# A change to a kernel

A Trainium2 kernel in raw Bass. Each change is traced through the code before it is run; then its result is given, and at the end why.

## The inputs

From the reference program:

~~~python
D_MODEL = 1024
BATCH = 1
SEQ = 256
DEPTH = 2
HEAD_DIM = 64
MLA_HEADS = D_MODEL // 2 // HEAD_DIM
MLA_NOPE = 64
MLA_ROPE = 32
MLA_QK = MLA_NOPE + MLA_ROPE
MLA_V = HEAD_DIM
Q_LORA = 3 * D_MODEL // 8
KV_LORA = D_MODEL // 4
ROPE_THETA = 10000.0
Q_BLOCK = 128
DIL_HEADS = D_MODEL // 2 // HEAD_DIM
DIL_HD = HEAD_DIM
DIL_PATTERNS = ((128, 1), (512, 4), (2048, 16))
DIL_Q_BLOCK = 64
N_BUCKETS = 32
MAX_DIST = 1024
MIX_WIDTH = MLA_HEADS * MLA_V + DIL_HEADS * DIL_HD
IN_SPLITS = (Q_LORA, KV_LORA, MLA_ROPE, DIL_HEADS * DIL_HD, DIL_HEADS * DIL_HD, DIL_HEADS * DIL_HD)
IN_WIDTH = sum(IN_SPLITS)
D_FF = 2816
CONV_W = 3
EPS = 1e-6
GRID_W = 64
CTX_LEN = 256
ATTN_W = D_MODEL // 2
N_Q_HEADS = ATTN_W // HEAD_DIM
N_KV_HEADS = max(1, N_Q_HEADS // 4)
GQA_GROUP = N_Q_HEADS // N_KV_HEADS
KV_W = N_KV_HEADS * HEAD_DIM
ROPE_AXIS_DIM = HEAD_DIM // 2
FOURIER_W = D_MODEL // 4
FOURIER_GROUPS = 4
FOURIER_GROUP_DIM = FOURIER_W // FOURIER_GROUPS
HYENA_BANDS = 16
def setup_inputs(seed=0):
    out = dict(first_inputs(seed))
    for name, value in second_inputs(seed + 1).items():
        if name != "x":
            out[name + "_2"] = value
    return out
def setup_inputs(seed=0):
    import zlib
    import numpy as np
    out = dict(_drawn_inputs(seed))
    spreads = {}
    factors = {'attn_norm': 7.655,
     'g_cq': 8.0,
     'g_ckv': 8.0,
     'g_mla_q': 8.0,
     'g_mla_k': 8.0,
     'g_dil_q': 8.0,
     'g_dil_k': 8.0,
     'conv_b': 5.238,
     'g_pre_mix_2': 3.54,
     'g_post_mix_2': 16.594,
     'g_post_ffn_2': 20.339,
     'g_q_2': 8.0,
     'g_k_2': 8.0,
     'b_hy_conv_2': 30.431,
     'hy_b1_2': 6.263,
     'hy_fr1_2': 8.0,
     'hy_b2_2': 4.174,
     'hy_fr2_2': 8.0,
     'b_ffn_conv_2': 7.129,
     'g_pre_ffn_2': 3.62}
    for name, (base, spread) in spreads.items():
        noise = np.random.default_rng([zlib.crc32(name.encode()), seed]).standard_normal(out[name].shape)
        drawn = base * np.exp(spread * noise) if base else spread * noise
        out[name] = jnp.asarray(drawn.astype(out[name].dtype))
    for name, factor in factors.items():
        out[name] = (out[name] * factor).astype(out[name].dtype)
    return out
~~~

## The kernel

This version passes the check below. Parts that the changes do not touch are left out, as marked.

~~~python
from contextlib import ExitStack
import numpy as np
import concourse.bass as bass
from concourse import mybir
F32 = mybir.dt.float32
I32 = mybir.dt.int32
FR = mybir.dt.float32r
ALU = mybir.AluOpType
ACT = mybir.ActivationFunctionType
AX_X = mybir.AxisListType.X
P = 128
SEQ, D, L = 256, 1024, 2
KD = D // P
NT = SEQ // P
HEADS, HD, MQK, ROPE = 8, 64, 96, 32
# ... lines 16 to 28 left out
SLOTS = 4
CH = 2048
TOEP = 384
PIECES = 3
# ... lines 33 to 39 left out
COL = {}
_at = 0
for _n, _r in COLS:
    COL[_n] = _at
    _at += _r
NCOLS = _at
NGRP = (NCOLS + P - 1) // P
def constants():
# ... lines 48 to 77 left out
    hot = np.zeros((33, 512))
    hot[buck, np.arange(512)] = 1.0
    cnt = (n <= 64) * 1 + ((n % 4 == 0) & (n <= 256)) * 1 + ((n % 16 == 0) & (n <= 1024)) * 1
    hot[32] = np.where(cnt > 0, np.log(np.maximum(cnt, 1)), -1e30)
# ... lines 82 to 89 left out
def build(nc, A, out, known):
# ... lines 91 to 93 left out
    def sem(name):
        return ctx.enter_context(nc.semaphore(name))
    with ctx:
        ring = sb("ring", [P, SLOTS, CH])
        xs = sb("xs", [P, 4, D])
# ... lines 99 to 102 left out
        colp = sb("colp", [P, NGRP * P])
        ident = sb("ident", [P, P])
# ... lines 105 to 115 left out
        eps_col = sb("eps_col", [P, 4])
        root = sb("root", [P, 16])
# ... lines 118 to 121 left out
        csil = sb("csil", [P, 8, 32])
# ... lines 123 to 146 left out
        stage = w_at(8192, NGRP, P)
        toep = w_at(0, HEADS, TOEP)
        rcs = w_at(3072, 2, NT, 16)
# ... lines 150 to 185 left out
        V_full = sem("V_full")
        V_free = sem("V_free")
# ... lines 188 to 192 left out
        cond_silu = sem("cond_silu")
# ... lines 194 to 207 left out
        ident_in = sem("ident_in")
# ... lines 209 to 211 left out
        ones_written = sem("ones_written")
# ... lines 213 to 220 left out
        rows_in = sem("rows_in")
        rows_normalised = sem("rows_normalised")
        silu_done = sem("silu_done")
        sine_arg = sem("sine_arg")
        sine_done = sem("sine_done")
        sum_of_squares = sem("sum_of_squares")
        table_in = sem("table_in")
# ... lines 228 to 234 stand in the diff
               "exp_done": exp_done, "ffn_act": ffn_act, "filter_abs": filter_abs, "filter_ready":
               filter_ready, "gain1_in": gain1_in, "gate_cols": gate_cols, "gate_stored": gate_stored, "gate_in": gate_in, "gqa_heads": gqa_heads,
               "head_squares": head_squares, "hyena_out": hyena_out, "hyena_prod": hyena_prod,
               "hyena_u": hyena_u, "ident_in": ident_in, "latent_norm": latent_norm, "mla_heads":
               mla_heads, "modulation_ready": modulation_ready, "ones_written": ones_written,
               "out_stored": out_stored, "head_sums": head_sums, "probs_ready": probs_ready, "residual_updated":
# ... lines 241 to 248 stand in the diff
        used = sem("chunk_used")
        count = {}
        marks = {}
        def mark(cat, *key, by=1):
            count[cat] = count.get(cat, 0) + by
            marks[(cat,) + key] = count[cat]
            if cat in ("V_free", "S_free"):
                marks[(cat,) + key] = marks[("n", cat[0]) + key] + 1
            return by
        def at(cat, *key):
            return known.get((cat,) + key, 1)
        def bank(kind, *key):
            n = known.get(("n", kind) + key, 0)
            return (PSV if kind == "V" else PSS)[:, n % 4, :]
        gate_dram = nc.dram_tensor("gate_scratch", [L, 32, P], F32, kind="Internal").ap()
        tab_dram = nc.dram_tensor("bias_scratch", [HEADS, 512], F32, kind="Internal").ap()
# ... lines 265 to 273 left out
        def col(name, k, rows=P):
            c = COL[name] + k
            return colp[0:rows, c:c + 1]
# ... lines 277 to 281 left out
        first_piece = {}
# ... lines 283 to 381 left out
        relb = ones33[0:33, 0:HEADS]
        hot = w_at(13568, 512)[0:33, :]
        tabrow = w_at(17792, 512)[0:HEADS, :]
        invf = w_at(14080, 16)
        sarg = view(S2, 0, 2, NT, 16)
# ... lines 387 to 410 left out
        def units_block1():
            u = []
            for h in range(8):
                r = slice(64 * (h % 2), 64 * (h % 2) + 64)
                u.append(dict(scores=[(dT[r, h // 2, t * P:(t + 1) * P], dT[r, 4 + h // 2, :], slice(t * SEQ, (t + 1) * SEQ))
                                      for t in range(NT)],
                              bias=[toep[:, h, P:P + SEQ], toep[:, h, 0:SEQ]], nseg=2, half=True,
                              pv=[(dvh[:, k, h, :], t, k, k) for t in range(NT) for k in range(NT)],
                              dst=(4 + h // 2, slice(SEQ, 512))))
            for h in range(8):
                u.append(dict(scores=[(qkT[0:MQK, h, t * P:(t + 1) * P], qkT[0:MQK, 8 + h, :], slice(t * SEQ, (t + 1) * SEQ))
                                      for t in range(NT)], bias=None, nseg=2, half=False,
                              pv=[(vh[:, k, h, :], t, k, k) for t in range(NT) for k in range(NT)],
                              dst=(h // 2, slice(SEQ, 512))))
            return u
        def units_block2(l):
            u = []
            for t in range(NT):
                for j in range(4):
                    for g in range(2):
                        r = slice(64 * g, 64 * g + 64)
                        u.append(dict(scores=[(bqT[r, j, t * P:(t + 1) * P], bqT[r, 4, :], slice(0, 512))],
                                      bias=None, nseg=1, half=True,
                                      pv=[(bv[:, k, g, :], 0, k, k) for k in range(4)],
                                      dst=(j, slice(t * P, (t + 1) * P))))
            if l == 0:
                for j in range(4):
                    for g in range(2):
                        r = slice(64 * g, 64 * g + 64)
                        u.append(dict(scores=[(bqT[r, j, SEQ + t * P:SEQ + (t + 1) * P], bqT[r, 4, SEQ:512], slice(t * SEQ, (t + 1) * SEQ))
                                              for t in range(NT)], bias=None, nseg=2, half=True,
                                      pv=[(bv[:, 2 + k, g, :], t, k, k) for t in range(NT) for k in range(NT)],
                                      dst=(j, slice(SEQ, 512))))
# ... lines 444 to 450 stand in the diff
                n *= d
            return n
        block = ctx.enter_context(nc.Block())
        @block.tensor
        def _(pe):
# ... lines 456 to 459 left out
            def open_(kind, *key):
                n = nth[kind]
                nth[kind] += 1
                marks[("n", kind) + key] = n
                if n >= 4:
                    pe.wait_ge(FREE[kind], n - 3)
                return (PSV if kind == "V" else PSS)[:, n % 4, :]
            def mm(o, a, b, start=True, stop=True):
                return pe.matmul(o, a, b, start=start, stop=stop, skip_group_check=True)
            def chunk():
# ... lines 470 to 473 left out
                pe.wait_ge(loaded[i % SLOTS], 32 * (i // SLOTS + 1))
# ... lines 475 to 483 left out
            def mm3(o, a, b, start, stop):
                settle(mm(o, a[0], b[0], start, False))
                mm(o, a[0], b[1], False, False)
                return mm(o, a[1], b[0], False, stop)
            def keep_clock(kind, n, width=256):
                b = (PSV if kind == "V" else PSS)[:, nth[kind] % 4, :]
                if n and nth[kind] >= 4:
                    pe.wait_ge(FREE[kind], nth[kind] - 3)
                for _ in range(n):
                    settle(mm(b[:, 0:width], ident[:, :], colp[:, 0:width] if width > P else ident[:, :]))
# ... lines 494 to 501 left out
            def transposes(kind, key, pairs, rows=P):
                b = open_(kind, *key)
                for k, (src, cols) in enumerate(pairs):
                    ins = pe.transpose(b[0:src.shape[-1], cols], src, ident[0:rows, 0:rows])
                    if k < len(pairs) - 1:
                        settle(ins)
                ins.then_inc(FULL[kind], mark(kind + "_full", *key))
# ... lines 509 to 523 left out
            def have_features(ph, tiles, spare=0):
                keep_clock("V", spare)
                pe.wait_ge(feat_split, at("feat_split", ph, tiles[-1]))
# ... lines 527 to 604 left out
            def modulation_step(l, cs, i):
                if i == 0:
                    pe.wait_ge(cond_silu, at("cond_silu", "all"))
# ... lines 608 to 630 left out
            def hyena_filter(l, part):
                ph = ("filter", l)
                hw1, hw2, hw3 = hws[l]
                if part == 0:
                    pe.wait_ge(block2_in, at("block2_in", "all"))
                    mm(open_("V", ph, "h1")[0:64, 0:SEQ], hw1, zt).then_inc(V_full, mark("V_full", ph, "h1"))
                if part == 1:
                    pe.wait_ge(sine_done, at("sine_done", ph, 1))
                    mm(open_("V", ph, "h2")[0:64, 0:SEQ], hw2, h1[0:64, :]).then_inc(V_full, mark("V_full", ph, "h2"))
                if part == 2:
                    pe.wait_ge(sine_done, at("sine_done", ph, 2))
                    for t in range(NT):
                        mm(open_("V", ph, "h3", t), h2[0:64, t * P:(t + 1) * P], hw3).then_inc(V_full, mark("V_full", ph, "h3", t))
                if part == 3:
                    pe.wait_ge(filter_abs, at("filter_abs", ph))
                    accum(open_("V", ph, "hnorm")[:, 0:HYW],
                          [(ones[:, :], habs[:, t, c * HYW:(c + 1) * HYW]) for t in range(NT) for c in range(2)], "V", (ph, "hnorm"))
                if part == 4:
                    pe.wait_ge(filter_ready, at("filter_ready", ph))
                    for f in range(2):
                        b = open_("V", ph, "KF", f)
# ... lines 652 to 654 left out
            def ffn(ph, ntok, tiles, act):
                for j in range(NJ):
                    if ph == ("b1", L - 1) and j in FILTER_AT:
                        hyena_filter(*FILTER_AT[j])
                    for g in range(2):
                        tile_split(ntok, ph, "up", j, g)
                banks = [(t, h, "VS"[t % 2], open_("VS"[t % 2], ph, "down", t, h)) for t in tiles for h in range(2)]
                for (t, h, kind, b), j, w in piece_order(banks, NJ, True):
                    if (t, h) == (0, 0):
                        pe.wait_ge(act_split, at("act_split", ph, j))
                    c, n = slice(t * P, (t + 1) * P), slice(h * 512, (h + 1) * 512)
                    ins = mm3(b[:, :], (hH[:, j % KD, c], hL[:, j % KD, c]), (w[0][:, 0, n], w[1][:, 0, n]), j == 0, j == NJ - 1)
# ... lines 667 to 688 stand in the diff
                        transposes("VS"[t], (ph, "lat", base, t),
                                   [(lat[:, t, off + k * P:off + (k + 1) * P], slice(k * P, k * P + P)) for k in range(kin)])
# ... lines 691 to 702 left out
                if l == 0:
                    pe.wait_ge(table_spread, at("table_spread", "all"))
                    for h in range(HEADS):
                        src = bands[0][:, h, :] if h < 5 else bands[5][:, h - 5, :]
                        ins = mm(open_("VS"[h % 2], "band", h)[:, 0:TOEP], flip, src)
# ... lines 708 to 710 left out
                for t in range(NT):
                    for g in range(2):
                        transposes("VS"[g], (ph, "dT", t, g),
                                   [(dqk[:, t, 8 * g + 2 * k:8 * g + 2 * k + 2, :].rearrange("p a b -> p (a b)"),
                                     slice(k * P, k * P + P)) for k in range(4)])
                def mla_transposes(t):
                    pe.wait_ge(mla_heads, at("mla_heads", ph))
                    for g in range(4):
                        transposes("VS"[g % 2], (ph, "qkT", t, g), [(qk[:, t, 4 * g + k, :], slice(k * P, k * P + P)) for k in range(4)])
# ... lines 720 to 726 left out
                have_features(ph + ("ffn",), range(NT), 4)
                ffn(ph, SEQ, range(NT), act1)
            for l in range(L):
# ... lines 730 to 759 left out
                for s in range(nt // 2):
                    keep_clock("V", 5 if s == 0 else 0)
                    pe.wait_ge(hyena_u, at("hyena_u", ph, s))
                    transposes("V", (ph, "uT", s), [(hy[:, 4 + c, s * SEQ + t * P:s * SEQ + (t + 1) * P],
                                                    slice((2 * t + c) * P, (2 * t + c + 1) * P)) for t in range(NT) for c in range(2)])
                    keep_clock("V", 1)
                    pe.wait_ge(V_free, at("V_free", ph, "uT", s))
                    for f in range(2):
                        b = open_("V", ph, "U", s, f)
# ... lines 769 to 772 left out
                    keep_clock("V", 2)
                    pe.wait_ge(hyena_prod, at("hyena_prod", ph, s))
                    b = open_("V", ph, "y", s)
# ... lines 776 to 780 left out
                keep_clock("V", 5 if last else 0)
                pe.wait_ge(gqa_heads, at("gqa_heads", ph))
                for t in range(4):
                    if t < nt:
                        transposes("V", (ph, "bqT", t), [(bqk[:, t, 2 * k:2 * k + 2, :].rearrange("p a b -> p (a b)"),
                                                          slice(k * P, k * P + P)) for k in range(4)])
                    transposes("S", (ph, "bkT", t), [(bqk[:, t, 8:10, :].rearrange("p a b -> p (a b)"), slice(0, P))])
# ... lines 788 to 793 left out
                    project_split(range(nt), [512] * nt, (ph, "out", c), tail=c == 1)
                to_features(ph + ("ffn",), range(nt), 1, MOD2[l]["ffn"], (9, 0) if last else (9, 0, 0, 3))
# ... lines 796 to 805 stand in the diff
                r = 0
                while r < rows:
# ... lines 808 to 824 stand in the diff
                        sp.wait_ge(used, n)
                    else:
                        sp.wait_ge(piece_split, n)
                v = slot_view(i)
                for (ks, cs, *rows), src in parts:
                    sp.dma_start(v[rows[0] if rows else slice(0, P), ks, cs], src).then_inc(loaded[i % SLOTS], 16)
        def ffn_products(gp, ph, ntok, act):
            def product(j):
                gp.wait_ge(silu_done, at("silu_done", ph, j))
                if j == 0 and ph[0] == "b1":
                    gp.wait_ge(V_free, at("V_free", ph, "out", 1, 1))
                if j == 0 and ph[0] == "b2":
                    gp.wait_ge(residual_updated, at("residual_updated", ph, "mix", ntok // P - 1))
                gp.wait_ge(V_free, at("V_free", ph, "up", j, 1))
                gp.tensor_tensor(act[:, j, 0:ntok], cbuf(2 * j)[:, 0:ntok], cbuf(2 * j + 1)[:, 0:ntok], ALU.mult).then_inc(ffn_act, mark("ffn_act", ph, j))
            def split(j):
# ... lines 841 to 843 left out
                if j >= KD:
                    gp.wait_ge(piece_used, first_piece[ph, "down"] + j - KD + 1)
# ... lines 846 to 856 left out
        def _(gp):
            def load(o, i, cat, *key):
                gp.dma_start(o, i).then_inc(SEM[cat], mark(cat, *key, by=16))
            gp.memset(ones[:, :], 1.0).then_inc(ones_written, mark("ones_written", "all"))
            gp.memset(ones33[:, :], 1.0).then_inc(ones_written, mark("ones_written", "all"))
            for i, n in enumerate((1, HD, MQK)):
                gp.memset(eps_col[:, i:i + 1], n * EPS).then_inc(ones_written, mark("ones_written", "all"))
            gp.memset(csil[:, :, :], 0.0).then_inc(ones_written, mark("ones_written", "all"))
            gp.memset(gmc[:, :, :], 1.0).then_inc(ones_written, mark("ones_written", "all"))
            gp.memset(stage[:, NGRP - 1, :], 0.0).then_inc(ones_written, mark("ones_written", "all"))
            gp.wait_ge(ones_written, at("ones_written", "all"))
# ... lines 868 to 874 left out
            for l in range(L):
                if l:
                    gp.wait_ge(mla_heads, at("mla_heads", ("b1", l - 1)))
# ... lines 878 to 883 left out
                if l == 0:
                    gp.wait_ge(V_free, at("V_free", "table"))
                    load(tab_dram, tabrow, "table_out", "all")
                    gp.wait_ge(table_out, at("table_out", "all"))
                    for h0, h1_ in ((0, 5), (5, 8)):
                        load(bands[h0], bass.AP(tab_dram.tensor, 512 * h0, [[1, P], [512, h1_ - h0], [1, TOEP]]),
                             "table_spread", "all")
                if l == L - 1:
                    gp.wait_ge(V_free, at("V_free", ("b1", l), "out", 1, 1))
                    for f in range(L):
                        for o, i in ((hws[f][0], A["hy_w1_2"][f]), (hws[f][1], A["hy_w2_2"][f]), (hws[f][2], A["hy_w3_2"][f])):
                            load(o, i, "block2_in", "all")
                    load(zt, A["k_zt"], "block2_in", "all")
                    for o, i in ((decay, "k_decay"), (dftF, "k_dftf"), (dftI, "k_dfti"), (foul, "k_foul"), (foud, "k_foud")):
                        load(o, A[i].rearrange("t p n -> p t n"), "block2_in", "all")
                    for t in range(NT):
                        load(xs[:, 2 + t, :], A["ctx_2"][0, t * P:(t + 1) * P, :], "block2_in", "all")
                    for f in range(L):
                        for j, nm in enumerate(("g_q_2", "g_k_2")):
                            load(gq2[:, f, j, :], A[nm][f:f + 1, :].to_broadcast([P, HD]), "block2_in", "all")
                ffn_products(gp, ("b1", l), SEQ, act1)
            for l in range(L):
                ph = ("b2", l)
                sides = 1 if l == L - 1 else 2
# ... lines 908 to 910 left out
                for w, stage_ in enumerate(("mix", "ffn")):
                    if w:
                        gp.wait_ge(residual_updated, at("residual_updated", ph, "mix", 2 * sides - 1))
# ... lines 914 to 916 left out
                ffn_products(gp, ph, SEQ if l == L - 1 else 512, act2)
            gp.wait_ge(residual_updated, at("residual_updated", ("b2", L - 1), "ffn", 1))
            for t in range(NT):
                load(out[0, t * P:(t + 1) * P, :], xs[:, t, :], "out_stored", "all")
            gp.wait_ge(out_stored, at("out_stored", "all"))
# ... lines 922 to 928 stand in the diff
                return 1
            def told(cat, *key):
                by = mark(cat, *key)
                newest[0], newest[1] = SEM[cat], marks[(cat,) + key]
                return by
            def wrap(x, k, r):
# ... lines 935 to 938 left out
                src = x
                for c in (C1, C2, C3):
                    v.scalar_tensor_tensor(r, k, -c, src, ALU.mult, ALU.add).then_inc(vector_step, step())
                    v.wait_ge(vector_step, steps[0])
                    src = r
# ... lines 944 to 957 left out
            def splits_to(q, ahead=PIECES - 1):
                q = same_section(q, min(q + ahead, len(pieces) - 1))
                while split_n[0] <= q:
                    p = split_n[0]
                    split_n[0] += 1
                    raw, hi, lo = piece_views(p)
                    v.wait_ge(piece_high, p + 1)
                    v.tensor_tensor(lo, raw, hi.bitcast(F32), ALU.subtract).then_inc(piece_split, told("piece_split", p))
            def split_out(dst, src, cat, *key):
                k, c = dst
                v.tensor_copy(hH[:, k, c], src).then_inc(vector_step, step())
                v.wait_ge(vector_step, steps[0])
                return v.tensor_tensor(hL[:, k, c], src, hH[:, k, c].bitcast(F32), ALU.subtract).then_inc(SEM[cat], told(cat, *key))
            def to_features(ph, tiles, gain, shift=None, mod=(0, ()), before=None):
                tiles = list(tiles)
                for i in range(len(tiles) + 2):
                    if i < len(tiles):
# ... lines 975 to 977 left out
                        v.wait_ge(root_ready, at("root_ready", ph, t))
# ... lines 979 to 986 stand in the diff
                        t = tiles[i - 1]
# ... lines 988 to 991 left out
                        for k in range(4):
                            o, src = raw_h[:, t % 2, k, :], b[:, k * P:(k + 1) * P]
                            if shift:
                                ins = v.tensor_scalar(o, src, gain(k, t), shift(k, t), ALU.mult, ALU.add)
                            else:
                                ins = v.tensor_scalar(o, src, gain(k, t), None, ALU.mult)
                        ins.then_inc(V_free, told("V_free", ph, "hT", t))
                    if i >= 2:
                        t = tiles[i - 2]
                        c = slice(t * P, (t + 1) * P)
# ... lines 1002 to 1005 left out
            def add_down(ph):
                def add(t):
                    if t >= NT:
                        return
                    for h in range(2):
                        v.wait_ge(FULL["VS"[t]], at("VS"[t] + "_full", ph, "down", t, h))
                        b = bank("VS"[t], ph, "down", t, h)
                        x = xs[:, t, h * 512:(h + 1) * 512]
                        v.tensor_tensor(x, x, b[:, :], ALU.add).then_inc(FREE["VS"[t]], told("VS"[t] + "_free", ph, "down", t, h))
                return add
            def attention(ph, units, l=0, mods={}, heads=None):
                n = len(units) // 2
                for p in range(n + 2):
                    if heads and p in (2, 3):
                        heads(p - 2)
                    for i in (2 * p, 2 * p + 1) if p < n else ():
# ... lines 1022 to 1033 left out
                        else:
                            v.wait_ge(S_full, at("S_full", ph, "score", i))
                            src = bank("S", ph, "score", i)
                            v.tensor_reduce(mx[:, m:m + g], src.rearrange("p (g k) -> p g k", g=g), AX_X, ALU.max, negate=True).then_inc(row_max, told("row_max", ph, i))
# ... lines 1038 to 1080 left out
                v.tensor_copy(mrow[:, :], bank("V", "modrow", l, c)).then_inc(V_free, told("V_free", "modrow", l, c))
            def modulation_col(l, c):
                v.wait_ge(V_full, at("V_full", "modcol", l, c))
                m = COL["b_mod_2"] + 48 * l + 4 * c
                v.tensor_tensor(modc[:, l, :, 4 * c:4 * c + 4], bank("V", "modcol", l, c)[:, 0:8].rearrange("p (m v) -> p v m", v=2),
                                colp[:, m:m + 4].unsqueeze(1).to_broadcast([P, 2, 4]), ALU.add).then_inc(V_free, told("V_free", "modcol", l, c))
            def hyena_filter(l, part):
                ph = ("filter", l)
                if part < 2:
# ... lines 1090 to 1092 left out
                    v.tensor_scalar(ha[0:64, :], bank("V", ph, h)[0:64, 0:SEQ], col(bn, l, 64), col(fn, l, 64),
                                    ALU.add, ALU.mult).then_inc(V_free, told("V_free", ph, h))
                    v.wait_ge(V_free, at("V_free", ph, h))
                    wrap(ha[0:64, :], hk[0:64, :], ha[0:64, :]).then_inc(sine_arg, told("sine_arg", ph, part + 1))
# ... lines 1097 to 1100 left out
                        v.tensor_tensor(hfil[:, t, :], bank("V", ph, "h3", t), decay[:, t, :], ALU.mult).then_inc(V_free, told("V_free", ph, "h3", t))
# ... lines 1102 to 1115 left out
                        v.tensor_copy(KFL[l][:, f_, :, :], bank("V", ph, "KF", f_).rearrange("p (r c) -> p r c", r=2)).then_inc(V_free, told("V_free", ph, "KF", f_))
            def ffn_taps(ph, ntok, wname, l):
                for j in range(NJ):
                    if ph == ("b1", L - 1) and j in FILTER_AT:
                        hyena_filter(*FILTER_AT[j])
                    b, k = [], []
                    for g in range(2):
                        splits_to(first_piece[ph, "up"] + 2 * j + g)
# ... lines 1124 to 1132 left out
                        taps(b[g], cbuf(2 * j + g)[:, 0:ntok], ntok, None, col(wname, l * 132 + 88 + u), False).then_inc(V_free, told("V_free", ph, "up", j, g))
# ... lines 1134 to 1139 left out
                v.tensor_tensor(x1, tmp[0], tmp[1], ALU.subtract).then_inc(vector_step, step())
                return v.tensor_tensor(x2, tmp[2], tmp[3], ALU.add)
# ... lines 1142 to 1149 stand in the diff
                v.wait_ge(rope_in, at("rope_in", "all"))
                v.tensor_copy(posf[:, :], posi[:, :]).then_inc(vector_step, step())
                v.wait_ge(vector_step, steps[0])
                for t in range(NT):
                    v.tensor_scalar(sar2[:, 0, t, :], invf, posf[:, t:t + 1], None, ALU.mult).then_inc(vector_step, step())
                v.wait_ge(vector_step, steps[0])
                f = "p a b -> p (a b)"
                wrap(sar2[:, 0, :, :].rearrange(f), sar3[:, 0, :, :].rearrange(f), sarg[:, 1, :, :].rearrange(f)).then_inc(vector_step, step())
                v.wait_ge(vector_step, steps[0])
                v.tensor_scalar(sarg[:, 0, :, :], sarg[:, 1, :, :], 0.5, None, ALU.mult).then_inc(sine_arg, told("sine_arg", "rope"))
                v.wait_ge(sine_done, at("sine_done", "rope"))
                v.tensor_tensor(rcs[:, 0, :, :], rcs[:, 0, :, :], rcs[:, 0, :, :], ALU.mult).then_inc(vector_step, step())
                v.wait_ge(vector_step, steps[0])
# ... lines 1163 to 1175 stand in the diff
                    b = bank("V", ph, "in", i, 0)
                    v.tensor_copy(o, b[:, :].rearrange("p (h d) -> p h d", h=8)).then_inc(V_free, told("V_free", ph, "in", i, 0))
                splits_to(first_piece[ph, "in", 0] + 3)
# ... lines 1179 to 1184 stand in the diff
                v.tensor_copy(lat[:, 0, QL:QL + KVL], b[:, 0:KVL])
                v.tensor_copy(qk[:, 0, 8:16, 64:96], b[:, KVL:KVL + ROPE].unsqueeze(1).to_broadcast([P, 8, ROPE])).then_inc(V_free, told("V_free", ph, "in", 1, 0))
                splits_to(first_piece[ph, "in", 2])
                v.wait_ge(root_ready, at("root_ready", ph, "lat", 3, 1))
                inverse(rr[:, 8:12], ss[:, 8:12], root[:, 8:12])
# ... lines 1190 to 1205 left out
                splits_to(first_piece[ph, "in", 4], 1)
# ... lines 1207 to 1210 left out
                v.wait_ge(sine_done, at("sine_done", "rope"))
                v.wait_ge(gain1_in, at("gain1_in", l))
                for i, f, o in ((0, 0, 0), (1, 1, 16), (2, 0, 16), (3, 1, 0)):
                    v.tensor_tensor(rtab[:, i, :, :, :], rcs[:, f, :, :].unsqueeze(2).to_broadcast([P, NT, 2, 16]),
# ... lines 1215 to 1218 left out
                if l == 0:
                    for h in range(0, HEADS, 2):
                        v.wait_ge(V_full, at("V_full", "band", h))
                        v.tensor_copy(toep[:, h, :], bank("V", "band", h)[:, 0:TOEP]).then_inc(V_free, told("V_free", "band", h))
# ... lines 1223 to 1255 left out
                        v.tensor_tensor(x, x, b[:, :], ALU.add).then_inc(V_free, told("V_free", ph, "out", c, t))
# ... lines 1257 to 1259 left out
                    v.tensor_tensor(x, x, bank("V", ph, "out", 1, t), ALU.add).then_inc(V_free, told("V_free", ph, "out", 1, t))
# ... lines 1261 to 1264 left out
            for l in range(L):
# ... lines 1266 to 1282 left out
                def post(stage_, tiles):
                    for t in tiles:
# ... lines 1285 to 1289 left out
                        v.tensor_tensor(xs[:, t, :], xs[:, t, :], mixo[:, t, :], ALU.add).then_inc(residual_updated, told("residual_updated", ph, stage_, t))
# ... lines 1291 to 1299 left out
                v.tensor_copy(grow[:, :], bank("V", ph, "gates")[0:32, 0:P]).then_inc(V_free, told("V_free", ph, "gates"))
# ... lines 1301 to 1358 left out
                    v.tensor_copy(uT.rearrange("p t c -> p (t c)"), b[:, :]).then_inc(V_free, told("V_free", ph, "uT", s))
# ... lines 1360 to 1388 left out
                    v.tensor_copy(bqT[:, 0:4, t * P:(t + 1) * P], b[:, :].rearrange("p (k n) -> p k n", k=4)).then_inc(V_free, told("V_free", ph, "bqT", t))
# ... lines 1390 to 1396 left out
                            v.tensor_copy(mixo[:, t, c * 512:(c + 1) * 512], b[:, :]).then_inc(V_free, told("V_free", ph, "out", c, t))
                        if c == 1:
                            post("mix", [t])
                v.wait_ge(residual_updated, at("residual_updated", ph, "mix", nt - 1))
# ... lines 1401 to 1408 left out
                        v.tensor_copy(mixo[:, t, h * 512:(h + 1) * 512], b[:, :]).then_inc(V_free, told("V_free", ph, "down", t, h))
# ... lines 1410 to 1413 left out
        def _(ac):
# ... lines 1415 to 1421 left out
            def splits_to(q, ahead=PIECES - 1):
                q = same_section(q, min(q + ahead, len(pieces) - 1))
                while split_n[0] <= q:
                    p = split_n[0]
                    split_n[0] += 1
                    raw, hi, lo = piece_views(p)
                    i = pieces[p][0]
                    if pieces[p - 1][0] != i or p == 0:
                        ac.wait_ge(loaded[i % SLOTS], 32 * (i // SLOTS + 1))
                    if p >= PIECES:
                        ac.wait_ge(piece_used, p - PIECES + 1)
                    copy(hi, raw).then_inc(piece_high, mark("piece_high", p))
            squared = []
            def sumsq(x, n, c, *key):
# ... lines 1436 to 1441 left out
                ac.activation(ss[:, c:c + 1], ss[:, c:c + 1], ACT.Identity, scale=1.0 / n, bias=eps_col[:, 0:1]).then_inc(root_ready, mark("root_ready", *key))
# ... lines 1443 to 1462 left out
            def attention(ph, units, heads=None):
                n = len(units) // 2
                for p in range(n + 1):
                    if heads and p in (2, 3):
                        heads(p - 2)
                    for i in (2 * p, 2 * p + 1) if p < n else ():
# ... lines 1469 to 1472 left out
                        if u["bias"] is not None:
                            ac.wait_ge(V_free, at("V_free", ph, "score", i))
                            src = probs(i)
                        else:
                            ac.wait_ge(row_max, at("row_max", ph, i))
                            ac.wait_ge(S_full, at("S_full", ph, "score", i))
                            src = bank("S", ph, "score", i)
                        for t in range(g):
                            ins = ac.activation(probs(i)[:, t * w:(t + 1) * w], src[:, t * w:(t + 1) * w], ACT.Exp,
# ... lines 1482 to 1491 left out
            def ffn_centre(ph, ntok, wname, bname, l):
                for j in range(NJ + 1):
                    if ph == ("b1", L - 1) and j - 1 in FILTER_AT:
                        f, part = FILTER_AT[j - 1]
                        if part < 2:
                            ac.wait_ge(sine_arg, at("sine_arg", ("filter", f), part + 1))
                            ac.activation((h1, h2)[part][0:64, :], ha[0:64, :], ACT.Sin).then_inc(sine_done, mark("sine_done", ("filter", f), part + 1))
# ... lines 1499 to 1501 left out
                    if j < NJ:
                        for g in range(2):
                            splits_to(first_piece[ph, "up"] + 2 * j + g)
# ... lines 1505 to 1511 left out
                    if j >= 1:
# ... lines 1513 to 1533 stand in the diff
                    b = bank("S", ph, "in", i, 1)
                    copy(o, b[:, :].rearrange("p (h d) -> p h d", h=8)).then_inc(S_free, mark("S_free", ph, "in", i, 1))
                splits_to(first_piece[ph, "in", 0] + 3)
# ... lines 1537 to 1542 stand in the diff
                copy(lat[:, 1, QL:QL + KVL], b[:, 0:KVL])
                copy(qk[:, 1, 8:16, 64:96], b[:, KVL:KVL + ROPE].unsqueeze(1).to_broadcast([P, 8, ROPE])).then_inc(S_free, mark("S_free", ph, "in", 1, 1))
# ... lines 1545 to 1559 left out
                splits_to(first_piece[ph, "in", 4], 1)
# ... lines 1561 to 1578 left out
                if l == 0:
                    for h in range(1, HEADS, 2):
# ... lines 1581 to 1604 left out
            for l in range(L):
# ... lines 1606 to 1610 left out
                for t in range(4):
                    if l:
                        ac.wait_ge(residual_updated, at("residual_updated", ("b2", l - 1), "ffn", t))
                    elif t < 2:
                        ac.wait_ge(FREE["VS"[t]], at("VS"[t] + "_free", ("b1", L - 1), "down", t, 1))
# ... lines 1616 to 1680 left out
                for t in range(nt):
                    ac.wait_ge(residual_updated, at("residual_updated", ph, "mix", t))
# ... lines 1683 to 1693 left out
def kernel(**inputs):
# ... lines 1695 to 1700 left out
    for _ in range(2):
        nc = _bacc.Bacc("TRN2", target_bir_lowering=False, num_devices=1)
        A = {n[3:]: nc.dram_tensor(n, a.shape, mybir.dt.from_np(a.dtype), kind="ExternalInput").ap() for n, a in arrays.items()}
# ... lines 1704 to 1707 left out
~~~

## The check

Each version is built for the chip and then run in the instruction-level simulator with its race detector on. The run must end, and the outputs must be finite and agree with the reference within bounds. A version can fail by a data race, a semaphore race, a deadlock, NaN or inf, wrong values, a read of memory that it has not written, or a refusal by the build. The simulator fills memory that was never written with NaN and refuses most reads of bytes that still belong to an earlier tile. The race detector takes semaphore waits and drains, with what follows from them, as order. Queue order serves between TensorE's matmuls and transposes, except in the row-tile case below; on another engine it does not order a compute instruction's write after an earlier compute instruction's read, whatever the distance. It also counts as data races, when nothing orders them, two engines on one PSUM bank and 32-partition quadrant, reads included; two matmuls from different row tiles of one tiling mode into one bank and quadrant; and two Pool instructions in which different Q7 cores both read or both write the same 16 partitions, the cores being counted from each operand's start partition. A wait on an engine's compute instruction covers its earlier compute instructions. Most reads of SBUF or PSUM bytes last written under another tensor's name are refused, padding included.

## Change 1, to the kernel above

~~~diff
--- before.py
+++ after.py
@@ -228,7 +228,8 @@
         table_out = sem("table_out")
         table_spread = sem("table_spread")
         vector_step = sem("vector_step")
-        x_in = sem("x_in")
+        x_in = [sem("x_in0"), sem("x_in1")]
+        first_rows_in = sem("first_rows_in")
         SEM = {"act_split": act_split, "feat_high": feat_high, "feat_split": feat_split, "piece_high": piece_high,
                "piece_split": piece_split, "V_full": V_full, "V_free": V_free, "S_full": S_full, "S_free": S_free, "block2_in":
                block2_in, "centre_tap": centre_tap, "cond_silu": cond_silu, "dil_heads": dil_heads,
@@ -241,8 +242,7 @@
                residual_updated, "rope_in": rope_in, "row_max": row_max, "rows_in": rows_in,
                "rows_normalised": rows_normalised, "silu_done": silu_done, "sine_arg": sine_arg,
                "sine_done": sine_done, "sum_of_squares": sum_of_squares, "table_in": table_in,
-               "table_out": table_out, "table_spread": table_spread, "vector_step": vector_step, "x_in":
-               x_in}
+               "table_out": table_out, "table_spread": table_spread, "vector_step": vector_step}
         FULL = {"V": V_full, "S": S_full}
         FREE = {"V": V_free, "S": S_free}
         loaded = [sem(f"loaded{i}") for i in range(SLOTS)]
@@ -444,7 +444,7 @@
             return u
         units1 = units_block1()
         units2 = [units_block2(l) for l in range(L)]
-        FILTER_AT = {2 * (5 * l + p) + 1: (l, p) for l in range(L) for p in range(5)}
+        FILTER_AT = {2 * (5 * l + p) + 3: (l, p) for l in range(L) for p in range(5)}
         def size(ap):
             n = 1
             for d in ap.shape[1:]:
@@ -667,22 +667,24 @@
                     if j == NJ - 1:
                         ins.then_inc(FULL[kind], mark(kind + "_full", ph, "down", t, h))
             pe.wait_ge(ident_in, at("ident_in", "all"))
-            keep_clock("V", 20, P)
-            pe.wait_ge(rows_in, at("rows_in", "all"))
-            for g in range(0, NGRP, 4):
-                transposes("V", ("cols", g), [(stage[:, g + k, :], slice(k * P, k * P + P)) for k in range(min(4, NGRP - g))])
+            keep_clock("V", 12, P)
+            pe.wait_ge(first_rows_in, at("first_rows_in", "all"))
+            transposes("V", ("first_cols",), [(stage[0:16, 0, :], slice(0, 16))], 16)
             for l in range(L):
                 ph = ("b1", l)
                 to_features(ph + ("mix",), range(NT), 0, MOD1[l]["start"])
                 if l == 0:
-                    pe.wait_ge(table_in, at("table_in", "all"))
-                    pe.wait_ge(ones_written, at("ones_written", "all"))
-                    ins = mm(open_("V", "table")[0:HEADS, 0:512], relb, hot)
-                    ins.then_inc(V_full, mark("V_full", "table"))
-                pe.wait_ge(V_free, at("V_free", "cols", 4))
-                have_features(ph + ("mix",), range(NT), (6, 4)[l])
+                    keep_clock("V", 10, P)
+                have_features(ph + ("mix",), range(NT), (0, 4)[l])
                 for i, n in enumerate((QL, KVL + ROPE, 512)):
                     project_split(range(NT), [n] * NT, (ph, "in", i))
+                    if l == 0 and i == 0:
+                        pe.wait_ge(rows_in, at("rows_in", "all"))
+                        for g in range(0, NGRP, 4):
+                            transposes("V", ("cols", g), [(stage[:, g + k, :], slice(k * P, k * P + P)) for k in range(min(4, NGRP - g))])
+                        pe.wait_ge(table_in, at("table_in", "all"))
+                        ins = mm(open_("V", "table")[0:HEADS, 0:512], relb, hot)
+                        ins.then_inc(V_full, mark("V_full", "table"))
                 for kin, base, off in ((3, 0, 0), (2, 3, QL)):
                     for t in range(NT):
                         pe.wait_ge(latent_norm, at("latent_norm", ph, base, t))
@@ -796,10 +798,14 @@
                 have_features(ph + ("ffn",), range(nt), 2)
                 ffn(ph, ntok, range(nt), act2)
                 modulation(1, MOD2[l]["end"])
-        def parameter_rows(eng, half):
+        def first_rows(eng):
+            src = A["attn_norm"].rearrange("a b -> (a b)").rearrange("(r n) -> r n", n=P)
+            eng.dma_start(stage[0:16, 0, :], src).then_inc(first_rows_in, mark("first_rows_in", "all", by=16))
+        def parameter_rows(eng):
             eng.wait_ge(ones_written, at("ones_written", "all"))
-            n = 0
             for name, rows in COLS:
+                if name == "attn_norm":
+                    continue
                 dims = " ".join("abc"[:len(A[name].shape)])
                 w = 64 if name in HALF else P
                 src = A[name].rearrange(f"{dims} -> ({dims})").rearrange("(r n) -> r n", n=w)
@@ -808,17 +814,15 @@
                     g, p0 = divmod(COL[name] + r, P)
                     k = min(rows - r, P - p0)
                     for c in range(0, P, w):
-                        n += 1
-                        if n % 2 == half:
-                            eng.dma_start(stage[p0:p0 + k, g, c:c + w], src[r:r + k, :]).then_inc(rows_in, mark("rows_in", "all", by=16))
+                        eng.dma_start(stage[p0:p0 + k, g, c:c + w], src[r:r + k, :]).then_inc(rows_in, mark("rows_in", "all", by=16))
                     r += k
         @block.sync
         def _(sp):
-            sp.dma_start(xs[:, 0, :], A["x"][0, 0:P, :]).then_inc(x_in, mark("x_in", "all", by=16))
-            sp.dma_start(xs[:, 1, :], A["x"][0, P:SEQ, :]).then_inc(x_in, mark("x_in", "all", by=16))
-            sp.dma_start(ident[:, :], A["k_ident"]).then_inc(ident_in, mark("ident_in", "all", by=16))
-            parameter_rows(sp, 0)
+            for t in range(NT):
+                sp.dma_start(xs[:, t, :], A["x"][0, t * P:(t + 1) * P, :]).then_inc(x_in[t], mark("x_in", t, by=16) and 16)
             for i, (kin, n, parts) in enumerate(chunks):
+                if i == SLOTS:
+                    parameter_rows(sp)
                 if i >= SLOTS:
                     who, n = freed[i - SLOTS]
                     if who == "pe":
@@ -922,7 +926,7 @@
         @block.vector
         def _(v):
             steps = [0]
-            newest = [x_in, at("x_in", "all")]
+            newest = [ident_in, at("ident_in", "all")]
             def step():
                 steps[0] += 1
                 mark("vector_step", steps[0])
@@ -979,8 +983,11 @@
                         inverse(rr[:, t:t + 1], ss[:, t:t + 1], root[:, t:t + 1])
                         v.tensor_scalar(xn[:, t % 2, :], xs[:, t, :], rr[:, t:t + 1], None, ALU.mult).then_inc(rows_normalised, told("rows_normalised", ph, t))
                     if i == 1 and ph == ("b1", 0, "mix"):
-                        columns()
-                        v.wait_ge(V_free, at("V_free", "cols", 4))
+                        v.wait_ge(V_full, at("V_full", "first_cols"))
+                        v.tensor_copy(colp[:, 0:16], bank("V", "first_cols")[:, 0:16]).then_inc(V_free, told("V_free", "first_cols"))
+                        v.wait_ge(V_free, at("V_free", "first_cols"))
+                    if i == 2 and ph == ("b1", 0, "mix"):
+                        splits_to(0, 0)
                     if i >= 1:
                         modulation_step(*mod, i - 1)
                     if 1 <= i <= len(tiles):
@@ -1142,8 +1149,9 @@
             def columns(*_):
                 for g in range(0, NGRP, 4):
                     n = min(4, NGRP - g) * P
+                    k = 0 if g else 16
                     v.wait_ge(V_full, at("V_full", "cols", g))
-                    v.tensor_copy(colp[:, g * P:g * P + n], bank("V", "cols", g)[:, 0:n]).then_inc(V_free, told("V_free", "cols", g))
+                    v.tensor_copy(colp[:, g * P + k:g * P + n], bank("V", "cols", g)[:, k:n]).then_inc(V_free, told("V_free", "cols", g))
             def table_and_angles():
                 v.wait_ge(V_full, at("V_full", "table"))
                 v.tensor_copy(tabrow, bank("V", "table")[0:HEADS, :]).then_inc(V_free, told("V_free", "table"))
@@ -1163,13 +1171,10 @@
                 v.tensor_scalar(rcs[:, 0, :, :], rcs[:, 0, :, :], -2.0, 1.0, ALU.mult, ALU.add).then_inc(vector_step, step())
             v.wait_ge(ident_in, at("ident_in", "all"))
             v.tensor_reduce(fold[:, :], ident[:, :].rearrange("p (j v) -> p v j", j=4)[:, 0:2, :], AX_X, ALU.add).then_inc(cond_pads, mark("cond_pads", "fold"))
-            v.wait_ge(x_in, at("x_in", "all"))
             for l in range(L):
                 ph = ("b1", l)
                 to_features(ph + ("mix",), range(NT), lambda k, t: col("attn_norm", l * 8 + k), mod=(0, MOD1[l]["start"]),
                             before=add_down(("b1", l - 1)) if l else None)
-                if l == 0:
-                    table_and_angles()
                 def input_rows(i, o):
                     splits_to(first_piece[ph, "in", i] + 3)
                     v.wait_ge(V_full, at("V_full", ph, "in", i, 0))
@@ -1179,6 +1184,11 @@
                 v.wait_ge(V_full, at("V_full", ph, "in", 0, 0))
                 b = bank("V", ph, "in", 0, 0)
                 v.tensor_copy(lat[:, 0, 0:QL], b[:, 0:QL]).then_inc(V_free, told("V_free", ph, "in", 0, 0))
+                if l == 0:
+                    splits_to(first_piece[ph, "in", 1], 0)
+                    columns()
+                    splits_to(first_piece[ph, "in", 1] + 1, 0)
+                    table_and_angles()
                 splits_to(first_piece[ph, "in", 1] + 3)
                 v.wait_ge(V_full, at("V_full", ph, "in", 1, 0))
                 b = bank("V", ph, "in", 1, 0)
@@ -1513,21 +1523,22 @@
                         ac.wait_ge(V_free, at("V_free", ph, "up", j - 1, 1))
                         o = cbuf(2 * (j - 1))[:, 0:ntok]
                         ac.activation(o, o, ACT.Silu).then_inc(silu_done, mark("silu_done", ph, j - 1))
-            parameter_rows(ac, 1)
-            ac.wait_ge(x_in, at("x_in", "all"))
+            ac.dma_start(ident[:, :], A["k_ident"]).then_inc(ident_in, mark("ident_in", "all", by=16))
+            first_rows(ac)
+            ac.wait_ge(ones_written, at("ones_written", "all"))
+            ac.activation(root[:, 0:1], eps_col[:, 0:1], ACT.Sqrt)
             for l in range(L):
                 ph = ("b1", l)
                 for t in range(NT):
                     if l:
                         ac.wait_ge(FREE["VS"[t]], at("VS"[t] + "_free", ("b1", l - 1), "down", t, 1))
+                    else:
+                        ac.wait_ge(x_in[t], 16)
                     sumsq(xs[:, t, :], D, t, ph + ("mix",), t)
                 if l == 0:
-                    ac.wait_ge(V_free, at("V_free", "cols", 4))
-                    ac.activation(csil[:, :, 0:2].rearrange("p k c -> p c k"), colp[:, COL["c_2"]:COL["c_2"] + 16].rearrange("p (c k) -> p c k", c=2), ACT.Silu).then_inc(cond_silu, mark("cond_silu", "all"))
+                    splits_to(first_piece[ph, "in", 0], 0)
+                    ac.wait_ge(V_free, at("V_free", "first_cols"))
                 to_features(ph + ("mix",), range(NT), lambda k, t: col("attn_norm", l * 8 + k))
-                if l == 0:
-                    ac.wait_ge(sine_arg, at("sine_arg", "rope"))
-                    ac.activation(rcs[:, :, :, :].rearrange("p a b c -> p (a b c)"), sarg.rearrange("p a b c -> p (a b c)"), ACT.Sin).then_inc(sine_done, mark("sine_done", "rope"))
                 def input_rows(i, o):
                     splits_to(first_piece[ph, "in", i] + 3)
                     ac.wait_ge(S_full, at("S_full", ph, "in", i, 1))
@@ -1537,6 +1548,12 @@
                 ac.wait_ge(S_full, at("S_full", ph, "in", 0, 1))
                 b = bank("S", ph, "in", 0, 1)
                 copy(lat[:, 1, 0:QL], b[:, 0:QL]).then_inc(S_free, mark("S_free", ph, "in", 0, 1))
+                if l == 0:
+                    splits_to(first_piece[ph, "in", 1] + 1, 0)
+                    ac.wait_ge(V_free, at("V_free", "cols", 4))
+                    ac.activation(csil[:, :, 0:2].rearrange("p k c -> p c k"), colp[:, COL["c_2"]:COL["c_2"] + 16].rearrange("p (c k) -> p c k", c=2), ACT.Silu).then_inc(cond_silu, mark("cond_silu", "all"))
+                    ac.wait_ge(sine_arg, at("sine_arg", "rope"))
+                    ac.activation(rcs[:, :, :, :].rearrange("p a b c -> p (a b c)"), sarg.rearrange("p a b c -> p (a b c)"), ACT.Sin).then_inc(sine_done, mark("sine_done", "rope"))
                 splits_to(first_piece[ph, "in", 1] + 3)
                 ac.wait_ge(S_full, at("S_full", ph, "in", 1, 1))
                 b = bank("S", ph, "in", 1, 1)
~~~

### Trace

1. The diff in order.
 - `x_in` becomes two semaphores, `first_rows_in` is new, and `x_in` leaves `SEM`.
 - `FILTER_AT` keys shift from `+1` to `+3`.
 - TensorE: 12 clock matmuls, a 16-row transpose `("first_cols",)`, 10 clock matmuls after the features, then `cols` and `table` after `in 0`. The waits on `ones_written` and `V_free("cols",4)` go.
 - DMA: `attn_norm` goes to `stage[0:16, 0, :]` from ACT; the other rows go from SP at `i == SLOTS`.
 - VectorE: `newest` starts at `ident_in`, `colp[:, 0:16]` is copied early, `splits_to(0, 0)` is added, `columns` skips 16 columns, `table_and_angles` moves, and the `x_in` wait goes.
 - ScalarE: the `ident` load, a Sqrt into `root[:, 0:1]`, per-tile `x_in`, and `csil` and the rope sine moved after `in 0`.

2. Semaphore lists. `mark("x_in", t, by=16) and 16` evaluates to 16, so each of `x_in[0]` and `x_in[1]` gets one DMA and ACT waits for 16 on each. The Trainium skill's DMA page says only the full 16 means all data has landed; one semaphore per tile meets that. No printed line uses `SEM["x_in"]`.

3. Does VectorE read `xs` unordered after losing `v.wait_ge(x_in, ...)`? Its first printed read, `v.tensor_scalar(xn[:, t % 2, :], xs[:, t, :], ...)`, follows `v.wait_ge(root_ready, at("root_ready", ph, t))`. ACT increments that in `sumsq`, after `ac.wait_ge(x_in[t], 16)`. The chain DMA, ACT, VectorE closes it. `newest` names `ident_in` at 16, which is always reached.

4. `FILTER_AT`. Keys are 3, 5, ..., 21. `NJ` is 2816/128 = 22, so the last is `NJ - 1`, inside the TensorE and VectorE loops. ACT tests `j - 1` with j up to 22, so 21 is met there too. Spacing stays 2: ACT does the sine of key f at j = f+1, and TensorE wants it at f+2. All three engines move together, so the V bank order still agrees.

5. First columns. `attn_norm` holds 2*1024/128 = 16 rows. DMA writes `stage[0:16, 0, :]`; TensorE waits on `first_rows_in`, then transposes with `ident[0:16, 0:16]` into `b[0:128, 0:16]`, filling all 128 partitions. VectorE copies `colp[:, 0:16]` and waits on its own `V_free`. This needs `COL["attn_norm"] == 0`; `COLS` is left out, though the skip of 16 in `columns` is consistent with it. The memset covers only `stage[:, NGRP - 1, :]`, and groups 0 and 4 exist, so it does not touch group 0.

6. Does the later `columns` collide with ACT or VectorE reading `attn_norm` columns? For g = 0 it writes `colp[:, 16:512]`, disjoint from 0:16. Layer 1 reads columns 8 to 15, written by the first copy. ACT waits for `V_free("first_cols")` before `to_features`.

7. V banks, assuming no modulation at the layer 0 start. `first_cols` n=0, hT0 n=1, hT1 n=2; the 10 clock matmuls use bank 3 without needing a wait because nth is 3. `in 0` takes n=3. `cols 0` is n=4 and waits `V_free` 1; `cols 4` is n=5 and waits 2; `table` is n=6 and waits 3; `in 1` is n=7 and waits 4. VectorE frees first_cols, hT0, hT1, in 0, cols 0, cols 4, table, in 1: the same order, so `marks + 1` is right for each.

8. Clock matmuls and `colp`. `keep_clock("V", 12, P)` and `keep_clock("V", 10, P)` have width P and read only `ident`. `have_features` gets spare 0, so no width-256 read of a partly written `colp` happens there. Later users shown, such as the ffn spare of 4, come after `latent_norm`, which VectorE's path reaches after `columns`.

9. `ones_written` no longer waited on by TensorE: is row 32 of `relb` ordered? GpSimd waits on `ones_written` before the loads in the omitted lines, and only its `load` marks a category from that queue; `table_in` therefore follows the memset of `ones33`. The last `stage` group is covered by SP's wait inside `parameter_rows` followed by `rows_in`. `csil` padding goes through ACT's own wait and `cond_silu`.

10. The added Sqrt writes `root[:, 0:1]`, which `sumsq` writes again. Its source is ordered by ACT's wait. The body of `sumsq` is partly left out; its final in-place update of `ss` and the `sum_of_squares` semaphore indicate an own-engine wait that would cover the earlier Sqrt.

11. Is there a cycle through the pieces? ACT splits piece 0 before waiting on `first_cols`; VectorE reaches `splits_to(0, 0)` at i = 2, after the first-column copy, so neither waits back. After `in 0`, pieces 0 to 3 are used. Piece 4 needs `piece_used` 2 and piece 5 needs 3, both met. ACT splits up to 5, then waits for `cols 4`; VectorE splits 4 and 5, does `columns` and enters `table_and_angles`. VectorE signals `sine_arg`, ACT does the sine, VectorE continues. TensorE reaches `cols` and `table` without needing piece 4. SP issues the parameter rows after chunks 0 to 3 and before waiting on `freed[0]`, so `rows_in` does not hang on TensorE.

12. `cond_silu` now comes after `S_full` of `in 0`. TensorE's `modulation_step` has `if i == 0: pe.wait_ge(cond_silu, ...)`. If `to_features` for layer 0 reaches that, TensorE waits for ACT, which waits for `in 0`: a cycle. The call in TensorE's `to_features` and the contents of `MOD1[0]["start"]` are left out. Nothing printed shows the wait being issued there for layer 0, but nothing excludes it, so this remains the main open point.

13. Longer lifetimes. `stage` (offset 8192), `hot` (13568), `invf` and `sarg` now live past the `lat[:, :, 0:QL]` copies. The placement of `lat`, `xn` and `raw_h` is left out. The printed `toep` 0:3072 and `rcs` at 3072 are clear of `stage`, which ends by 9216 at most, and `toep` is written later anyway.

14. Weighing. Every printed ordering closes. The riskiest new access is the split fill of `colp`, closed by `V_free("first_cols")` and the 16-column skip. The residual doubts are the `cond_silu` wait and unseen overlays. The forecast is a pass, with deadlock the next likeliest.

Verdict before the run: it passes the check (chance of passing: 64 in 100).

### Result

The version passed the check. It also gave the right result on a Trainium2 chip.

## Why change 1 passed

A near version failed with a data race:

~~~text
RaceCondition: Single-core race (core 0)
WRITE(colp) without proper synchronization with prior op READ(colp) which is PE instruction #30, but this WRITE is only synchronized with PE instructions through #13.
Prior Instruction I-85 :  PE Matmult out=[dt.float32@psv_set+1536:[[2048, 128], [1, 256]]] in=[dt.float32@colp_set:[[1024, 128], [1, 256]], dt.float32@ident_set:[[128, 128], [1, 128]]] start_tensor_calc=True stop_tensor_calc=True tile_size=(128, 128) tile_position=(0, 0) 
Current Instruction I-11717 : DVE TensorCopy wait:S[V_full]>=1 out=[dt.float32@colp_set:[[1024, 128], [1, 16]]] in=[dt.float32@psv_set:[[2048, 128], [1, 16]]]  update:S[V_free]++1
~~~

From that version to this one:

~~~diff
--- before.py
+++ after.py
@@ -674,5 +674,7 @@
                 ph = ("b1", l)
                 to_features(ph + ("mix",), range(NT), 0, MOD1[l]["start"])
-                have_features(ph + ("mix",), range(NT), (6, 4)[l])
+                if l == 0:
+                    keep_clock("V", 10, P)
+                have_features(ph + ("mix",), range(NT), (0, 4)[l])
                 for i, n in enumerate((QL, KVL + ROPE, 512)):
                     project_split(range(NT), [n] * NT, (ph, "in", i))
~~~

The weak place is `colp` once it is filled in two stages. `keep_clock` defaults to width 256, and then its moving operand is `colp[:, 0:width]`. The starting kernel ran that filler after `pe.wait_ge(V_free, at("V_free", "cols", 4))`, when both copies were done. The change removes that wait and moves `columns` behind `in 0`.

What keeps it right is `keep_clock("V", 10, P)` with spare 0 for layer 0. At width P the expression `colp[:, 0:width] if width > P else ident[:, :]` picks `ident`, and spare 0 issues no matmul.

The near version kept `(6, 4)[l]`. Its message names PE instruction #30 reading 256 columns of `colp` into `psv_set+1536`, which is bank 3. The DVE copy of 16 columns waits only for `V_full>=1`, which covers PE through #13: 12 clock matmuls plus the transpose. With likely 8 transposes for each of two tiles, #30 is the first filler.

The copy can finish before or after that read, and no wait orders them. The deciding rule, from the message and the stated checker, is that a write needs a wait covering an earlier read on another engine. The near version on the chip: not run.

The trace in hindsight. Step 8 decided it: "read only `ident`", with spare 0, removes the read that failed in the near version.

One false step: 9, "only its `load` marks a category from that queue". The memsets there mark `ones_written`, and `ffn_products` marks `ffn_act` on the same queue. Its claim about `table_in` also rests on left-out lines.

Step 14 ranks the split fill with `V_free("first_cols")` first; the near version's fault was the filler read that step 8 had closed.

Steps 5, 10, 12 and 13 lean on left-out lines: `COLS`, the body of `sumsq`, the modulation call, the overlays. The pass settles step 12's possible `cond_silu` cycle and leaves no overlay failure for this check; the chip result was also right.

To carry over. When a change fills a buffer in stages and drops the wait for the full fill, check every filler or warm-up matmul whose operand is that buffer, including one chosen by a default width, against each write that fills it, the first included.
